# A change to a kernel

A Trainium2 kernel in raw Bass. Each change is traced through the code before it is run; then its result is given, and at the end why.

## The inputs

From the reference program:

~~~python
D_MODEL = 2048
BATCH = 1
SEQ = 128
DEPTH = 1
DEC_BATCH = 1
DEC_SEQ = 512
PAST_LEN = 128
GRID_W = 64
RW_HEADS = 16
RW_HEAD = 64
RW_DIM = RW_HEADS * RW_HEAD
DECAY_LORA = 64
AAA_LORA = 64
GATE_LORA = 128
RW_LN_EPS = 64e-5
HG_HEADS = 8
HG_DK = 128
HG_DV = 128
HG_KDIM = HG_HEADS * HG_DK
HG_VDIM = HG_HEADS * HG_DV
HG_CHUNK = 32
N_EXPERTS = 16
EXPERT_FF = 1024
CAPACITY_FACTOR = 2
NORM_EPS = 1e-6
N_MOD = 6
RW_COLS = 3 * RW_DIM + 2 * DECAY_LORA + 2 * AAA_LORA + GATE_LORA
HG_COLS = 3 * HG_KDIM + 2 * HG_VDIM
GATE_COLS = 2 * D_MODEL
IN_COLS = RW_COLS + HG_COLS + GATE_COLS
kernel_name = 'hybrid_rwkv7_hgrn2_ecmoe_diffusion_step'
_drawn_inputs = setup_inputs
def setup_inputs(seed: int = 0) -> dict:
    key = jax.random.key(seed)
    ks = iter(jax.random.split(key, 32))
    nrm = lambda shape, scale: jax.random.normal(next(ks), shape, jnp.float32) * scale
    uni = lambda shape, lo, hi: jax.random.uniform(next(ks), shape, jnp.float32, lo, hi)
    D = D_MODEL
    return {
        'x_prompt': nrm((BATCH, SEQ, D), 1.0),
        'x_sample': nrm((DEC_BATCH, DEC_SEQ, D), 1.0),
        'c': nrm((DEC_BATCH, D), 1.0),
        'state_rwkv': nrm((DEC_BATCH, DEPTH, 2, RW_HEADS, RW_HEAD, RW_HEAD), 0.5),
        'state_hgrn': nrm((DEC_BATCH, DEPTH, 2, HG_HEADS, HG_DK, HG_DV), 0.5),
        'c_ctx': nrm((D,), 1.0),
        'norm1_g': 1.0 + nrm((DEPTH, D), 0.02),
        'norm2_g': 1.0 + nrm((DEPTH, D), 0.02),
        'final_norm_g': 1.0 + nrm((D,), 0.02),
        'ada_w': nrm((DEPTH, D, N_MOD * D), D ** -0.5),
        'ada_b': nrm((DEPTH, N_MOD * D), 0.02),
        'w_in': nrm((DEPTH, D, IN_COLS), D ** -0.5),
        'rw_mu': uni((DEPTH, 2, RW_COLS), 0.0, 0.5),
        'rw_w0': uni((DEPTH, 2, RW_DIM), -5.0, 1.0),
        'rw_w2': nrm((DEPTH, 2, DECAY_LORA, RW_DIM), 0.5 * DECAY_LORA ** -0.5),
        'rw_a0': nrm((DEPTH, 2, RW_DIM), 0.5),
        'rw_a2': nrm((DEPTH, 2, AAA_LORA, RW_DIM), 0.5 * AAA_LORA ** -0.5),
        'rw_g2': nrm((DEPTH, GATE_LORA, RW_DIM), GATE_LORA ** -0.5),
        'rw_k_k': 0.85 + nrm((DEPTH, RW_DIM), 0.05),
        'rw_k_a': 1.0 + nrm((DEPTH, RW_DIM), 0.05),
        'rw_r_k': nrm((DEPTH, RW_HEADS, RW_HEAD), 0.1),
        'rw_ln_w': 1.0 + nrm((DEPTH, RW_DIM), 0.05),
        'rw_ln_b': nrm((DEPTH, RW_DIM), 0.02),
        'hg_lb': nrm((DEPTH + 1, 2, HG_KDIM), 1.0),
        'hg_norm_g': 1.0 + nrm((DEPTH, HG_VDIM), 0.02),
        'w_br_rwkv': nrm((DEPTH, RW_DIM, D), RW_DIM ** -0.5),
        'w_br_hgrn': nrm((DEPTH, HG_VDIM, D), HG_VDIM ** -0.5),
        'w_out': nrm((DEPTH, D, D), D ** -0.5),
        'moe_router': nrm((DEPTH, D, N_EXPERTS), D ** -0.5),
        'moe_w_gate': nrm((DEPTH, N_EXPERTS, D, EXPERT_FF), D ** -0.5),
        'moe_w_up': nrm((DEPTH, N_EXPERTS, D, EXPERT_FF), D ** -0.5),
        'moe_w_down': nrm((DEPTH, N_EXPERTS, EXPERT_FF, D), EXPERT_FF ** -0.5),
    }
def setup_inputs(seed=0):
    import zlib
    import numpy as np
    out = dict(_drawn_inputs(seed))
    spreads = {}
    factors = {'state_rwkv': 16.63,
     'state_hgrn': 8.0,
     'norm1_g': 2.673,
     'norm2_g': 3.02,
     'final_norm_g': 8.193,
     'rw_ln_w': 3.312,
     'rw_ln_b': 17.669,
     'hg_norm_g': 5.307}
    for name, (base, spread) in spreads.items():
        noise = np.random.default_rng([zlib.crc32(name.encode()), seed]).standard_normal(out[name].shape)
        drawn = base * np.exp(spread * noise) if base else spread * noise
        out[name] = jnp.asarray(drawn.astype(out[name].dtype))
    for name, factor in factors.items():
        out[name] = (out[name] * factor).astype(out[name].dtype)
    return out
~~~

## The kernel

This version passes the check below. Parts that the changes do not touch are left out, as marked.

~~~python
from contextlib import ExitStack, contextmanager
import math
import concourse.bass as bass
from concourse import mybir
P = 128
D = 2048
KT = D // P
NS, NP = 512, 128
T = NS + NP
TT = T // P
GRID_W = 64
RW_HEADS, RW_DIM = 16, 1024
PAIRS = RW_HEADS // 2
L = 64
NCH = T // L
BL = L // 2
HG_HEADS = 8
# ... lines 18 to 37 left out
    before = nc.snapshot_sems()
# ... lines 39 to 41 left out
def bcast(ap, n, axis):
    v = ap.unsqueeze(axis)
    shape = list(v.shape)
    shape[axis] = n
    return v.broadcast_to(shape)
def stage_modulation(nc, I, S):
    with ExitStack() as ctx:
        sb = lambda name, shape, dt=F32: ctx.enter_context(nc.sbuf_tensor(name, shape, dt))
# ... lines 50 to 58 left out
        part = [sb(f"part{i}", [P, 512]) for i in range(2)]
        cond, pick = S["cond"], S["pick"]
        ps = ctx.enter_context(nc.psum_tensor("psA", [P, 8, 512], F32))
# ... lines 62 to 108 left out
        def _(pool):
            C = S["consts"]
            steps = [0]
            def link(ins):
                steps[0] += 1
                ins.then_inc(s_id, 1)
                pool.wait_ge(s_id, steps[0])
# ... lines 116 to 178 left out
        def _(act):
            act.wait_ge(s_ptab, 3)
            nc.scalar.activation(th[:, :], S["ptab"][:, 0, C_S:C_S + 2 * KT], ACT.Tanh, scale=0.5).then_inc(s_th, 1)
            def copy(n):
# ... lines 183 to 185 left out
                nc.scalar.activation(part[n % 2][:, :], ps[:, n % BANKS, :], ACT.Copy).then_inc(s_part, 1)
# ... lines 187 to 194 left out
            nc.scalar.activation(std[:, :], ssq[:, :], ACT.Sqrt, scale=1.0 / D, bias=S["consts"]["eps"][:, 0:1]).then_inc(s_std, 1)
# ... lines 196 to 198 left out
        def _(dve):
            steps = [0]
            def link(ins):
                steps[0] += 1
                ins.then_inc(s_v, 1)
                dve.wait_ge(s_v, steps[0])
# ... lines 205 to 218 left out
            for i in range(4):
                js = slice(4 * i, 4 * i + 4)
                dve.wait_ge(s_mod, 2 * i + 2)
                for m in range(2):
                    c = KT * m + 4 * i
                    ins = nc.vector.tensor_tensor(modT[:, c:c + 4, :], ps[:, 3, 8 * m:8 * m + 8].rearrange("p (n s) -> p n s", s=2),
# ... lines 225 to 237 left out
GROUPS = ((0, 4), (4, 4), (8, 2))
HALF = T // 2
# ... lines 240 to 244 left out
def chunks(ap):
    return ap.rearrange("p (c l) -> p c l", l=L)
def make_masks(nc, pool, s_m, C):
    n = [0]
    def link(ins):
        n[0] += 1
        ins.then_inc(s_m, 1)
        pool.wait_ge(s_m, n[0])
    def sel(ap, op, base, pattern, cm):
        link(nc.gpsimd.affine_select(out=ap, in_=ap, compare_op=op, fill=0.0, base=base, pattern=pattern,
                                     channel_multiplier=cm))
    bd = C["bd"]
    link(nc.gpsimd.memset(bd[:, :, :, :], 1.0))
    sel(bd[:, 0], ALU.is_ge, 0, [[-L, 2], [0, L]], 1)
    sel(bd[:, 0], ALU.is_ge, L - 1, [[L, 2], [0, L]], -1)
# ... lines 260 to 266 stand in the diff
            sel(cm[q, 3 * d, :], ALU.is_gt, 0, p, cm_step)
            sel(cm[q, 3 * d + 1, :], ALU.is_gt, 0, p, cm_step)
            sel(cm[q, 3 * d + 2, :], ALU.is_ge, 0, p, cm_step)
    link(nc.gpsimd.memset(C["ci"][:, :], 0.0))
    for h in range(2):
        link(nc.gpsimd.affine_select(out=C["ci"][L * h:L * h + L, :], in_=C["ci"][L * h:L * h + L, :],
                                     compare_op=ALU.not_equal, fill=1.0, base=0, pattern=[[-1, L]],
# ... lines 274 to 283 left out
        link(nc.vector.scalar_tensor_tensor(out=o[:, :, 1:w], in0=r[:, :, 0:w - 1], scalar=mu0, in1=o[:, :, 1:w],
                                            op0=ALU.mult, op1=ALU.add))
        link(nc.vector.scalar_tensor_tensor(out=o[:, :, 0:w - 1], in0=r[:, :, 1:w], scalar=mu1, in1=o[:, :, 0:w - 1],
                                            op0=ALU.mult, op1=ALU.add))
# ... lines 288 to 293 left out
def stage_lora(nc, I, S):
    with ExitStack() as ctx:
        sb = lambda name, shape, dt=F32: ctx.enter_context(nc.sbuf_tensor(name, shape, dt))
# ... lines 297 to 300 left out
        ps = ctx.enter_context(nc.psum_tensor("psL", [P, 8, 512], F32))
# ... lines 302 to 323 left out
        def _(act):
            for i in range(3):
                act.wait_ge(s_p, i + 1)
                nc.scalar.activation(as_halves(raw[:, i, :]), half_view(ps, 2 * i), ACT.Copy).then_inc(s_raw, 1)
            act.wait_ge(s_mix, 1)
            nc.scalar.activation(lora[:, 0, :], lora[:, 0, :], ACT.Tanh).then_inc(s_th, 1)
            nc.scalar.activation(lora[:, 2, :], lora[:, 2, :], ACT.Tanh, scale=0.5).then_inc(s_th, 1)
# ... lines 331 to 333 left out
            def link(ins):
                steps[0] += 1
                ins.then_inc(s_v, 1)
                dve.wait_ge(s_v, steps[0])
# ... lines 338 to 347 left out
def stage_rwkv(nc, I, O, S):
    with ExitStack() as ctx:
        sb = lambda name, shape, dt=F32: ctx.enter_context(nc.sbuf_tensor(name, shape, dt))
        C = S["consts"]
        sems = {}
        def sem(name):
            if name not in sems:
                sems[name] = nc.alloc_semaphore("rw_" + name)
            return sems[name]
# ... lines 357 to 359 left out
        kk, kds, ysum, outr = (sb(n, [P, T]) for n in ("kk", "kds", "ysum", "outr"))
        t1, t2, t3, t4, t5 = (sb(f"t{i}", [P, T]) for i in range(1, 6))
        lor = sb("lorasum", [P, 2, 2, T])
        gate = [sb(f"gate{i}", [P, T]) for i in range(2)]
        t6, t7, t8 = (raw[:, i, :] for i in range(3))
# ... lines 365 to 378 stand in the diff
        block = ctx.enter_context(nc.Block())
        g2, lora, ci = [S["lw"][:, i] for i in range(2)], S["lora"], C["ci"]
        blockones = C["bd"][:, 0].rearrange("p g l -> p (g l)")
        def cols(b, n, width, at=0):
            return ps[:, b, at:at + n * width].rearrange("p (c l) -> p c l", l=width)
        order = [[c if c < 8 else c for c in range(NCH)], [7 - j for j in range(8)] + [9, 8]]
# ... lines 385 to 398 left out
        TILES = 3 + 7 * PAIRS - 3
        TILE = 2 * KT
        first_gate = lambda r: 3 + 7 * r
# ... lines 402 to 407 stand in the diff
        def _(sp):
            win = I["w_in"][0].rearrange("(k p) n -> p k n", p=P)
            for n in range(3, TILES):
# ... lines 411 to 425 left out
        def _(pool):
            for r in range(PAIRS):
                if r:
                    pool.wait_ge(sem("final_out"), 32 * r)
                for d in both:
                    pool.dma_start(s0[:, d, :], I["state_rwkv"][0, 0, d].rearrange("h v k -> (h v) k")[r * P:(r + 1) * P, :])\
                        .then_inc(sem("s0_in"), 16)
                def store_gate(i):
                    pool.wait_ge(sem("tile_taken"), first_gate(r) + i + 1)
# ... lines 435 to 446 left out
                for d in both:
                    for i, (q, at) in enumerate(zip(quarter, column)):
                        nc.gpsimd.tensor_copy(X[d][q, :, 0, at], X[d][q, :, 2, 0:BL]).then_inc(sem("tt_placed"), 1)
                    for i in far[d]:
                        nc.gpsimd.memset(X[d][quarter[i], :, 0, BL * d:BL * d + BL], 0.0).then_inc(sem("tt_placed"), 1)
# ... lines 452 to 462 left out
        def _(pe):
            W = lambda name, n: pe.wait_ge(sem(name), n)
            done = [0]
            def fill(count):
                for p in range(done[0], min(done[0] + count, TILES * TILE)):
                    n, i = divmod(p, TILE)
                    h, k = divmod(i, KT)
                    if i == 0:
                        pe.wait_ge(S["rw_in"][n % SLOTS], 16 * (n // SLOTS + 1))
                        if n >= 2:
                            W("tile_taken", n - 1)
                    mm = nc.tensor.matmul(ps[:, 2 * (n % 2) + h, 0:HALF], w[n % SLOTS][:, k, :], S["hT"][:, k, h * HALF:(h + 1) * HALF],
                                          start=(k == 0), stop=(k == KT - 1))
                    if i == TILE - 1:
                        mm.then_inc(sem("tile_done"), 1)
                    done[0] = p + 1
            def sums(lhsT, rhs, b):
                for h in range(2):
                    mm = nc.tensor.matmul(ps[:, b + h, 0:HALF], lhsT, rhs[:, h * HALF:(h + 1) * HALF], start=True, stop=True)
                return mm
            def heads(out, lhsT, rhs, start=True, stop=True, part=False, cross=0):
                for h in range(2):
                    q, at = (slice(L * i, L * i + L) for i in (h, h ^ cross))
                    mm = nc.tensor.matmul(out[at], lhsT[q], rhs[q], start=start, stop=stop, skip_group_check=part)
                return mm
# ... lines 488 to 514 stand in the diff
                    for c in cs:
                        for i, F in enumerate((Bc, Kc)):
                            for d in both:
                                mm = heads(cols(6 + d, n, P)[:, c - c0, i * L:(i + 1) * L], F[d][:, c, :], ci, cross=d)
                                if c == cs[-1] and i:
# ... lines 520 to 523 left out
                return mm
            def inverse(r):
                last = 6 * (r + 1)
                W("m_ready", last)
# ... lines 528 to 533 stand in the diff
                        for k, (c0, n) in enumerate(HALVES):
                            q = (i * 2 + d) * UNITS + k
                            if i:
                                W("inv_copied", inv_copied(r, q - 2 * UNITS))
                            if i >= 2:
                                W("inv_added", inv_added(r, q - 2 * UNITS))
                            for c in range(c0, c0 + n):
                                o = cols(4 + q % 4, n, 3 * BL)[:, c - c0, :]
# ... lines 542 to 560 left out
                for k, (c0, n) in enumerate(HALVES):
                    y, t = cols(4 + 2 * k, n, BL), cols(5 + 2 * k, n, BL)
                    for c in range(c0, c0 + n):
                        for d in both:
                            for i, j in zip(near[d], far[d]):
                                nc.tensor.matmul(y[quarter[i], c - c0, :], X[d][quarter[j], c, 0, BL * d:BL * d + BL],
                                                 X[d][quarter[j], c, 2, 0:BL], start=True, stop=True)
                        for d in both:
                            for i in near[d]:
# ... lines 570 to 626 stand in the diff
                W("y_added", 2 * r + 1)
            fill(3 * TILE)
            for r in range(PAIRS):
                pe.wait_ge(S["lw_in"][r % 2], 80 * (r // 2 + 1))
                if r:
                    W("round_done", r)
                    W("ln_root", r)
                for step in both:
# ... lines 635 to 647 left out
                for c in range(NCH):
                    mm = heads(ps[:, 6 + c // 8, (c % 8) * L:(c % 8 + 1) * L], mix[:, 2, c * L:(c + 1) * L], ci)
                mm.then_inc(sem("v_turned"), 1)
                fill(68)
                W("v_taken", r + 1)
                W("kk_max", r + 1)
                W("factors", 8 * r + 8)
# ... lines 655 to 663 stand in the diff
                W("y_added", 2 * r + 2)
                sums(blockones, ysum[:, :], 6).then_inc(sem("mean_sums"), 1)
                fill(8)
                W("bonus_ready", r + 1)
                sums(g2[r % 2][:, 2, :], lora[:, 2, :], 4).then_inc(sem("gate_sums"), 1)
                W("y_centred", r + 1)
                W("y_squares", r + 1)
                sums(blockones, t2[:, :], 6).then_inc(sem("var_sums"), 1)
                fill(first_gate(r + 1) * TILE - done[0])
        @block.scalar
        def _(act):
            W = lambda name, n: act.wait_ge(sem(name), n)
            A = nc.scalar.activation
            def take_raw(n, i, r):
# ... lines 678 to 680 left out
                A(as_halves(raw[:, i, :]), half_view(ps, 2 * (n % 2)), ACT.Copy).then_inc(sem("tile_taken"), 1)
            def take_gate(r, i):
# ... lines 683 to 686 left out
                A(as_halves(gate[i % 2][:, :]), half_view(ps, 2 * (n % 2)), ACT.Tanh, scale=0.5).then_inc(sem("tile_taken"), 1)
            for i in range(3):
                take_raw(i, i, 0)
            for r in range(PAIRS):
                last = r == PAIRS - 1
# ... lines 692 to 701 left out
                A(Vn[0][:, :, :].rearrange("p c l -> p (c l)"), ps[:, 6:8, :].rearrange("p a n -> p (a n)")[:, 0:T], ACT.Copy).then_inc(sem("v_taken"), 1)
                W("kk_max", r + 1)
                A(t4[:, :], t4[:, :], ACT.Sqrt).then_inc(sem("kk_root"), 1)
                for d in both:
                    W("logs", 2 * r + d + 1)
                    A(etot[d][:, :], tot[:, :], ACT.Exp).then_inc(sem("exps"), 1)
                    A(t6, t5[:, :], ACT.Exp).then_inc(sem("exps"), 1)
                    A(t7, t4[:, :], ACT.Exp).then_inc(sem("exps"), 1)
                    A(t8, t4[:, :], ACT.Exp, scale=-1.0).then_inc(sem("exps"), 1)
# ... lines 711 to 716 stand in the diff
                    for d in both:
                        for k, (c0, n) in enumerate(HALVES):
                            q = (i * 2 + d) * UNITS + k
# ... lines 720 to 725 left out
                            A(X[d][:, c0:c0 + n, 1, 0:w], cols(4 + q % 4, n, 3 * BL)[:, :, 0:w], ACT.Copy).then_inc(sem("inv_copied"), 1)
                if not last:
                    take_raw(first_gate(r) + 4, 0, r + 1)
                for k, (c0, n) in enumerate(HALVES):
# ... lines 730 to 739 stand in the diff
                if not last:
                    take_raw(first_gate(r) + 5, 1, r + 1)
                W("y_centred", r + 1)
                A(t2[:, :], t4[:, :], ACT.Square).then_inc(sem("y_squares"), 1)
                W("var_sums", r + 1)
                A(as_halves(t5[:, :]), half_view(ps, 6), ACT.Sqrt, scale=1.0 / L, bias=C["eps"][:, 1:2]).then_inc(sem("ln_root"), 1)
                if not last:
                    take_raw(first_gate(r) + 6, 2, r + 1)
        @block.vector
        def _(dve):
# ... lines 750 to 752 left out
            def link(ins):
                line[0] += 1
                ins.then_inc(sem("vector_line"), 1)
                W("vector_line", line[0])
            def did(ins, name, n):
                ins.then_inc(sem(name), 1)
                W(name, n)
            for r in range(PAIRS):
# ... lines 761 to 767 left out
                    W("tile_taken", i + 1 if r == 0 else first_gate(r) - 3 + i + 1)
# ... lines 769 to 777 left out
                for d in both:
# ... lines 779 to 800 left out
                    V.tensor_tensor(KR[d][:, :, 0, :], chunks(kk[:, :]), chunks(t6), ALU.mult).then_inc(sem("factors"), 1)
                    V.tensor_tensor(KR[d][:, :, 1, :], chunks(rT), chunks(t7), ALU.mult).then_inc(sem("factors"), 1)
                    V.tensor_tensor(Bc[d][:, :, :], chunks(l2), chunks(t8), ALU.mult).then_inc(sem("factors"), 1)
# ... lines 804 to 806 left out
                for h in both:
                    V.tensor_copy(Vn[1][L * (1 - h):L * (1 - h) + L, :, :], Vn[0][L * h:L * h + L, :, :]).then_inc(sem("v_crossed"), 1)
                for g, (c0, n) in enumerate(GROUPS):
                    cs = slice(c0, c0 + n)
                    two = lambda d, b: cols(b + d, n, P).rearrange("p c (g l) -> p c g l", g=2)
# ... lines 812 to 827 stand in the diff
                            q = (i * 2 + d) * UNITS + k
                            W("inv_sums", 2 * UNITS * LEV * r + q + 1)
                            if i < LEV - 1:
                                W("inv_copied", inv_copied(r, q))
                            if i > 1:
# ... lines 833 to 854 stand in the diff
                        if j == 8:
# ... lines 856 to 868 stand in the diff
                V.tensor_tensor(ysum[:, 0:NS], ysum[:, 0:NS], ps[:, 7, :], ALU.add).then_inc(sem("y_added"), 1)
                link(V.tensor_tensor(t1[:, :], kds[:, :], rT, ALU.mult))
                did(V.tensor_scalar(t1[:, :], t1[:, :], pp[:, 8:9], None, ALU.mult), "bonus_products", r + 1)
                for d in both:
                    W("final_turned", 2 * r + d + 1)
                    if r:
                        W("final_out", 32 * r)
# ... lines 876 to 896 left out
def stage_hgrn(nc, I, O, S):
    with ExitStack() as ctx:
        sb = lambda name, shape, dt=F32: ctx.enter_context(nc.sbuf_tensor(name, shape, dt))
        C = S["consts"]
        sems = {}
        def sem(name):
            if name not in sems:
                sems[name] = nc.alloc_semaphore("hg_" + name)
            return sems[name]
# ... lines 906 to 910 left out
        both = range(2)
# ... lines 912 to 927 left out
        ps = ctx.enter_context(nc.psum_tensor("psH", [P, 8, 512], F32))
        block = ctx.enter_context(nc.Block())
        wide = lambda b: ps[:, b:b + 2, :].rearrange("p a n -> p (a n)")[:, 0:T]
# ... lines 931 to 946 left out
        def _(sp):
            win = I["w_in"][0].rearrange("(k p) n -> p k n", p=P)
            s0 = lambda d: I["state_hgrn"][0, 0, d].rearrange("h k v -> (h k) v")
# ... lines 950 to 961 left out
            for r in range(HG_HEADS):
# ... lines 963 to 965 left out
                for d, c in ((0, 0), (1, TT - 2)):
                    sp.dma_start(st[d][:, c, :], s0(d)[r * P:(r + 1) * P, :]).then_inc(sem("s0_in"), 16)
# ... lines 968 to 983 left out
            def link(ins):
                n[0] += 1
                ins.then_inc(sem("mask_steps"), 1)
                pool.wait_ge(sem("mask_steps"), n[0])
# ... lines 988 to 1008 left out
        def _(pe):
# ... lines 1010 to 1012 left out
            def fill(count):
                for p in range(done[0], min(done[0] + count, TILES * TILE)):
                    n, k2 = divmod(p, TILE)
                    h, k = divmod(k2, KT)
                    r, i = divmod(n, HKINDS)
                    b = 2 * (n % 2)
                    if k2 == 0:
                        pe.wait_ge(w_in[i], 16 * (r + 1))
                        if n >= 2:
                            W("raw_taken", n - 1)
                    mm = nc.tensor.matmul(ps[:, b + h, 0:HALF], w[i][:, k, :], S["hT"][:, k, h * HALF:(h + 1) * HALF],
                                          start=(k == 0), stop=(k == KT - 1))
                    if k2 == TILE - 1:
                        mm.then_inc(sem("projected"), 1)
                    done[0] = p + 1
# ... lines 1028 to 1081 left out
        def _(act):
# ... lines 1083 to 1085 left out
            A(lbp[:, 0, :], lbp[:, 0, :], ACT.Tanh, scale=0.5).then_inc(sem("lb_tanh"), 1)
# ... lines 1087 to 1101 left out
            for r in range(HG_HEADS):
                last = r == HG_HEADS - 1
                W("v_turned", r + 1)
                A(vn[:, :, :].rearrange("p a b -> p (a b)"), wide(4), ACT.Copy).then_inc(sem("vn_ready"), 1)
                if not last:
                    take_raw(r + 1, range(3))
                for d in both:
                    W("k_turned", 2 * r + d + 1)
                    A(kn[d][:, :, :].rearrange("p a b -> p (a b)"), wide(4 + 2 * d), ACT.Copy).then_inc(sem("kn_ready"), 1)
# ... lines 1111 to 1113 left out
                A(osq[:, :], wide(4), ACT.Square).then_inc(sem("o_squares"), 1)
                W("norm_sums", r + 1)
                A(as_halves(rt[:, :]), half_view(ps, 6), ACT.Sqrt, scale=1.0 / P, bias=C["eps"][:, 0:1]).then_inc(sem("norm_root"), 1)
# ... lines 1117 to 1119 left out
        def _(dve):
# ... lines 1121 to 1126 left out
            def link(ins):
                step(ins)
                W("vector_line", line[0])
            def did(ins, name, n):
                ins.then_inc(sem(name), 1)
                W(name, n)
# ... lines 1133 to 1139 left out
            for r in range(HG_HEADS):
# ... lines 1141 to 1156 left out
                def scale(l):
# ... lines 1158 to 1225 left out
def stage_merge(nc, I, S):
    with ExitStack() as ctx:
        sb = lambda name, shape, dt=F32: ctx.enter_context(nc.sbuf_tensor(name, shape, dt))
# ... lines 1229 to 1233 left out
        part = [sb(f"mpart{i}", [P, 512]) for i in range(2)]
# ... lines 1235 to 1241 left out
        ps = ctx.enter_context(nc.psum_tensor("psM", [P, 8, 512], F32))
# ... lines 1243 to 1311 left out
        def _(act):
            for j in range(KT):
# ... lines 1314 to 1316 left out
                nc.scalar.activation(part[j % 2][:, :], ps[:, 6, :], ACT.Copy).then_inc(s_part, 1)
        @block.vector
        def _(dve):
            def mod(j):
# ... lines 1321 to 1331 left out
                nc.vector.tensor_tensor(modT[:, c:c + 4, :], ps[:, 7, 0:8].rearrange("p (n s) -> p n s", s=2),
                                        bcast(ptab[:, 0, c:c + 4], 2, 2), ALU.add).then_inc(s_modT, 1)
            for j in range(KT):
# ... lines 1335 to 1347 left out
                nc.vector.tensor_tensor(S["mergedT"][:, j, NS:T], th[s][:, 0, NS:T], th[s][:, 1, NS:T], ALU.add).then_inc(s_mix, 1)
# ... lines 1349 to 1352 left out
            nc.vector.scalar_tensor_tensor(out=S["A2"][:, :, :], in0=modT[:, 4 * KT:5 * KT, :], scalar=1.0,
                                           in1=bcast(ptab[:, 2, G2:G2 + KT], 2, 2), op0=ALU.add, op1=ALU.mult).then_inc(s_A2, 1)
            dve.wait_ge(s_mix, KT)
            dve.wait_ge(s_A2, 1)
def stage_out_norm(nc, I, S):
    with ExitStack() as ctx:
        sb = lambda name, shape, dt=F32: ctx.enter_context(nc.sbuf_tensor(name, shape, dt))
# ... lines 1360 to 1365 left out
        wr, part = sb("wr", [P, KT, 32]), sb("rpart", [P, P])
# ... lines 1367 to 1369 left out
        ps = ctx.enter_context(nc.psum_tensor("psO", [P, 8, 512], F32))
# ... lines 1371 to 1381 left out
        bank = lambda n, t: (5 * n + t) % 8 if n < LAST else (7, 0)[t % 2]
        uses = [(n, t) for n in range(NG) for t in range(TT)]
        order = {u: i for i, u in enumerate(uses)}
# ... lines 1385 to 1420 left out
        def _(pe):
# ... lines 1422 to 1449 left out
            def logits(t):
                pe.wait_ge(s_rc, t + 1)
                nc.tensor.matmul(ps[:, 6, t * NE:(t + 1) * NE], part[:, :], S["pick16"][:, :], start=True, stop=True).then_inc(s_lg, 1)
# ... lines 1453 to 1488 left out
        def _(act):
# ... lines 1490 to 1496 left out
            def halves(t):
                s = 0 if t < TT - 1 else 1
                act.wait_ge(s_ht, t + 1)
                for k in range(8):
                    A(h2T[:, k, t * P:(t + 1) * P], ps[:, 1 + k // 4, (k % 4) * P:(k % 4 + 1) * P], ACT.Identity,
                      scale=A2[:, k, s:s + 1], bias=modT[:, 3 * KT + k, s:s + 1]).then_inc(s_h2a, 1)
            def copy(t):
# ... lines 1504 to 1506 left out
                A(part[:, :], ps[:, 5, 0:P], ACT.Copy).then_inc(s_rc, 1)
# ... lines 1508 to 1510 left out
            for t in range(TT):
                squares(LAST, t)
                act.wait_ge(s_v, t + 1)
                A(root[:, t:t + 1], var[:, t:t + 1], ACT.Sqrt, scale=1.0 / D, bias=S["consts"]["eps"][:, 0:1]).then_inc(s_root, 1)
# ... lines 1515 to 1524 left out
        def _(dve):
# ... lines 1526 to 1537 left out
            def norm(t):
                dve.wait_ge(s_q, order[LAST, t] + 1)
# ... lines 1540 to 1569 left out
            def link(ins):
                steps[0] += 1
                ins.then_inc(s_v, 1)
                dve.wait_ge(s_v, steps[0])
# ... lines 1574 to 1576 left out
            V.tensor_tensor(ex[:, :, :], lg, bcast(mx[:, :], NE, 2), ALU.subtract).then_inc(s_lr, 1)
# ... lines 1578 to 1585 left out
def expert_order():
    gate_up = lambda e: [("gu", e, k, g) for k in range(KT // KC) for g in range(2)]
    down = lambda e: [("dn", e, m, 0) for m in range(FF // P)]
    order = gate_up(0)
    for e in range(1, NE):
        order = order + gate_up(e) + down(e - 1)
# ... lines 1592 to 1607 left out
def stage_experts(nc, I, S):
    with ExitStack() as ctx:
        sb = lambda name, shape, dt=F32: ctx.enter_context(nc.sbuf_tensor(name, shape, dt))
# ... lines 1611 to 1618 left out
        order = expert_order()
# ... lines 1620 to 1634 left out
        ps = ctx.enter_context(nc.psum_tensor("psE", [P, 8, 512], F32))
# ... lines 1636 to 1655 left out
            def link(ins):
                steps[0] += 1
                ins.then_inc(s_oh, 1)
                pool.wait_ge(s_oh, steps[0])
# ... lines 1660 to 1690 left out
        def _(pe):
            ident = S["consts"]["ident"]
            T = nc.tensor.transpose
# ... lines 1694 to 1794 left out
        def _(act):
            A = nc.scalar.activation
            for e in range(NE):
                act.wait_ge(s_gus, e + 1)
                A(hid[:, :], ps[:, 0, :], ACT.Tanh, scale=0.5).then_inc(s_tanh, 1)
# ... lines 1800 to 1807 left out
        def _(dve):
# ... lines 1809 to 1811 left out
            def link(ins):
                steps[0] += 1
                ins.then_inc(s_v, 1)
                dve.wait_ge(s_v, steps[0])
# ... lines 1816 to 1830 left out
            def silu(e):
# ... lines 1832 to 1836 left out
                for c, (h, _, _, b, at, n) in enumerate(parts):
                    dve.wait_ge(s_vs, 2 * e + c + 1)
                    last = V.tensor_tensor(h[:, :], h[:, :], ps[:, b, at:at + n], ALU.mult)
# ... lines 1840 to 1888 left out
        sb = lambda name, shape, dt=F32: ctx.enter_context(nc.sbuf_tensor(name, shape, dt))
# ... lines 1890 to 1928 left out
def build_layer(nc, I, O):
    with ExitStack() as ctx:
        sb = lambda name, shape, dt=F32: ctx.enter_context(nc.sbuf_tensor(name, shape, dt))
        S = {"consts": {"ident": sb("ident", [P, P]), "bd": sb("bdmask", [P, 1, 2, L]), "cm": sb("cmask", [P, 6, L]),
                        "ci": sb("cident", [P, L]), "ns": sb("nstart", [P, T]), "ones": sb("ones", [P, P]), "eps": sb("epsv", [P, 2])},
# ... lines 1934 to 1938 left out
             "outr": nc.dram_tensor("outr_scratch", (PAIRS, P, T), F32, kind="Internal").ap(),
# ... lines 1940 to 1946 left out
        with nc.sbuf_tensor("hT", [P, KT, T], F32) as hT, nc.sbuf_tensor("slot0", [P, KT, P], F32) as w0,\
                nc.sbuf_tensor("slot1", [P, KT, P], F32) as w1, nc.sbuf_tensor("slot2", [P, KT, P], F32) as w2:
            S["hT"], S["slots"] = hT, [w0, w1, w2]
            with nc.sbuf_tensor("lora", [P, 3, T], F32) as lora, nc.sbuf_tensor("lw", [P, 2, 3, P], F32) as lw:
# ... lines 1951 to 1974 left out
def kernel(**inputs):
# ... lines 1976 to 1979 left out
    arrays, I, O = {}, {}, {}
    for name in _INS:
        a = _np.ascontiguousarray(inputs[name])
        arrays[f"in_{name}"] = a
        I[name] = nc.dram_tensor(f"in_{name}", a.shape, F32, kind="ExternalInput").ap()
# ... lines 1985 to 1989 left out
~~~

## The check

Each version is built for the chip and then run in the instruction-level simulator with its race detector on. The run must end, and the outputs must be finite and agree with the reference within bounds. A version can fail by a data race, a semaphore race, a deadlock, NaN or inf, wrong values, a read of memory that it has not written, or a refusal by the build. The simulator fills memory that was never written with NaN and refuses most reads of bytes that still belong to an earlier tile.

## Change 1, to the kernel above

~~~diff
--- before.py
+++ after.py
@@ -260,7 +260,7 @@
     cm = C["cm"]
     link(nc.gpsimd.memset(cm[:, :, :], 1.0))
     for d in range(2):
-        link(nc.gpsimd.memset(cm[:, 3 * d, :], -1.0))
+        link(nc.gpsimd.memset(cm[:, 3 * d:3 * d + 2, :], -1.0))
     for h in range(2):
         q = slice(L * h, L * h + L)
         for d, (p, cm_step) in enumerate((([[1, L]], -1), ([[-1, L]], 1))):
@@ -365,14 +365,16 @@
         pp, dp, tot = sb("pp", [P, 15]), sb("dp", [P, 9]), sb("tot", [P, NCH])
         both = range(2)
         KR, BK = ([sb(f"{n}{d}", [P, NCH, 2, L]) for d in both] for n in ("KR", "BK"))
-        Bc, Kc = ([sb(f"{n}{d}", [P, NCH, L]) for d in both] for n in ("Bc", "Kc"))
-        AR = [sb(f"AR{d}", [P, NCH, 2, L]) for d in both]
-        X = [sb(f"X{d}", [P, NCH, 4, L]) for d in both]
-        Ak, Rk = ([AR[d][:, :, i, :] for d in both] for i in range(2))
+        BC = WZ = [sb(f"BC{d}", [P, NCH, 2, L]) for d in both]
+        Bc, Kc = ([BC[d][:, :, i, :] for d in both] for i in range(2))
+        Rk = [sb(f"Rk{d}", [P, NCH, L]) for d in both]
+        KT_ = [chunks(t[:, :]) for t in (t4, t5)]
+        X = [sb(f"X{d}", [P, NCH, 5, L]) for d in both]
         Rb = [X[d][:, :, 3, :] for d in both]
+        AT = [X[d][:, :, 4, :] for d in both]
         etot = [sb(f"etot{d}", [P, NCH]) for d in both]
         Sc = [sb(f"Sc{d}", [P, 2, L]) for d in both]
-        Ec, nR, cSA = ([sb(f"{n}{d}", [P, L]) for d in both] for n in ("Ec", "nR", "cSA"))
+        Ec, cSA = ([sb(f"{n}{d}", [P, L]) for d in both] for n in ("Ec", "cSA"))
         Vn = [sb(f"Vn{d}", [P, NCH, L]) for d in both]
         s0 = sout = sb("s0", [P, 2, L])
         ps = ctx.enter_context(nc.psum_tensor("psR", [P, 8, 512], F32))
@@ -402,6 +404,10 @@
         scan_bank = lambda r, d, j: (4 if j % 2 == 0 else 2 * (1 - r % 2)) + d
         scan_part = lambda r, d, j, i: ps[:, scan_bank(r, d, j), i * L:(i + 1) * L]
         late_bank = lambda r: 2 * (r % 2)
+        SETS = [GROUPS, (GROUPS[1], GROUPS[0], GROUPS[2])]
+        set_bank = lambda r, d, g: (4, 2 * (1 - r % 2), 6)[g] + d
+        ends = lambda j: j != 7 and j != 9
+        decays = lambda r, j: 9 * r + sum(1 for i in range(j) if ends(i)) + 1
         inv_copied = lambda r, q: r * INV + q + 1
         inv_added = lambda r, q: r * INV + q + 1 - 2 * UNITS
         @block.sync
@@ -488,27 +494,36 @@
             def grams(r):
                 for g, (c0, n) in enumerate(GROUPS):
                     u = 2 * (3 * r + g)
-                    factor = lambda d, c: KR[d][:, c].rearrange("p g l -> p (g l)")
                     cs = range(c0, c0 + n)
+                    wide = lambda t, d, c: t[d][:, c].rearrange("p g l -> p (g l)")
                     if u:
                         W("g3_taken", u)
                     for c in cs:
                         for d in both:
-                            mm = heads(cols(4 + d, n, P)[:, c - c0, :], Bc[d][:, c, :], factor(d, c), cross=d)
+                            mm = heads(cols(4 + d, n, P)[:, c - c0, :], Bc[d][:, c, :], wide(KR, d, c), cross=d)
                             if c == cs[-1]:
                                 mm.then_inc(sem("g1"), 1)
                     if u:
                         W("bk_taken", u)
                     for c in cs:
                         for d in both:
-                            mm = heads(cols(6 + d, n, P)[:, c - c0, :], Kc[d][:, c, :], factor(d, c))
+                            mm = heads(cols(6 + d, n, L)[:, c - c0, :], Kc[d][:, c, :], KR[d][:, c, 1, :])
                             if c == cs[-1]:
                                 mm.then_inc(sem("g2"), 1)
+                    if g == 0:
+                        W("tile_taken", first_gate(r) + 2)
+                    else:
+                        W("kr_taken", u)
+                    for c in cs:
+                        for d in both:
+                            mm = heads(cols(late_bank(r) + d, n, L)[:, c - c0, :], KR[d][:, c, 0, :], ci, cross=d)
+                            if c == cs[-1]:
+                                mm.then_inc(sem("kr_turned"), 1)
                     fill(2 if g < 2 else 1)
                     W("m_ready", u + 2)
                     for c in cs:
                         for d in both:
-                            mm = heads(cols(4 + d, n, L)[:, c - c0, :], KR[d][:, c, 0, :], Bc[d][:, c, :], cross=d)
+                            mm = heads(cols(4 + d, n, P)[:, c - c0, :], KR[d][:, c, 0, :], wide(BC, d, c), cross=d)
                             if c == cs[-1]:
                                 mm.then_inc(sem("g3"), 1)
                     W("g2_taken", u + 2)
@@ -528,6 +543,7 @@
                 W("g2_taken", last)
                 W("g3_taken", last)
                 W("bk_taken", last)
+                W("kr_taken", last)
                 W("tt_begun", 4 * last)
                 for i in range(LEV):
                     for d in both:
@@ -570,57 +586,64 @@
                                 mm = nc.tensor.matmul(t[quarter[i], c - c0, :], X[d][quarter[i], c, 2, 0:BL], ci[quarter[i], column[i]],
                                                       start=True, stop=True)
                     mm.then_inc(sem("far_sums"), 1)
-                fill(5)
+                fill(4)
                 W("far_taken", UNITS * (r + 1))
+                W("s0_in", 32 * (r + 1))
+                for d in both:
+                    heads(ps[:, 7, 256 + d * L:256 + (d + 1) * L], s0[:, d, :], ci).then_inc(sem("s0_turned"), 1)
                 for c in range(NCH):
                     mm = blocks(cols(6, NCH, BL)[:, c, :], lambda j: YT[quarter[j], c, 1, :], lambda j: YT[quarter[j], c, 0, :])
                 mm.then_inc(sem("corner"), 1)
-            def scan(r):
+            def through_inverse(r):
                 W("tt_placed", 12 * (r + 1))
                 W("corner_placed", 4 * (r + 1))
-                W("s0_in", 32 * (r + 1))
+                for d in both:
+                    W(f"state_ready{d}", 11 * r + 1)
                 W("tile_taken", min(first_gate(r) + 5, TILES))
+                for g in range(3):
+                    for d in both:
+                        c0, n = SETS[d][g]
+                        for c in range(c0, c0 + n):
+                            o = cols(set_bank(r, d, g), n, P)[:, c - c0, :]
+                            heads(o[:, 0:L], KT_[d][:, c, :], X[d][:, c, 0, :], cross=d)
+                            mm = heads(o[:, L:P], AT[d][:, c, :], X[d][:, c, 0, :], cross=d)
+                        mm.then_inc(sem(f"wz_sums{d}"), 1)
+            def scan(r):
                 W("v_crossed", 2 * (r + 1))
+                for d in both:
+                    W(f"wz_taken{d}", 3 * (r + 1))
                 def sums_of(d, j):
                     c = order[d][j]
                     return ps[:, 6 + d, c * L:(c + 1) * L] if c < 8 else ps[:, late_bank(r) + d, HALF + (c - 8) * L:HALF + (c - 7) * L]
                 def from_values(j):
                     for d in (1, 0):
-                        heads(scan_part(r, d, j, 1), Ak[d][:, order[d][j], :], Vn[0][:, order[d][j], :], stop=j == 8, part=True, cross=d)
+                        mm = heads(scan_part(r, d, j, 2), WZ[d][:, order[d][j], 1, :], Vn[0][:, order[d][j], :], stop=j == 8, part=True, cross=d)
+                        if j == 8:
+                            mm.then_inc(sem(f"sa_sums{d}"), 1)
                     for d in (1, 0):
-                        mm = heads(scan_part(r, d, j, 0), BK[d][:, order[d][j], 1, :], Vn[d][:, order[d][j], :], start=False, stop=False, part=True, cross=d)
-                        if j == 8:
-                            mm.then_inc(sem(f"r_sums{d}"), 1)
+                        heads(scan_part(r, d, j, 0), BK[d][:, order[d][j], 1, :], Vn[d][:, order[d][j], :], start=False, stop=False, part=True, cross=d)
                 def causal(d, j):
                     c = order[d][j]
                     heads(sums_of(d, j), Vn[0][:, c, :], Rk[d][:, c, :], start=j == 0, stop=False, part=True)
                     if j != 8:
                         heads(sums_of(d, j), Sc[d][:, j % 2, :], KR[d][:, c, 1, :], start=False, stop=False, part=True)
-                for d in both:
-                    heads(scan_part(r, d, 1, 0), s0[:, d, :], ci).then_inc(sem("s0_turned"), 1)
                 from_values(0)
                 for j in range(NCH):
-                    q = j % 2
-                    hs = j != 8
                     for d in both:
                         W(f"state_ready{d}", 11 * r + j + 1)
-                        if hs:
-                            heads(scan_part(r, d, j, 1), KR[d][:, order[d][j], 0, :], Sc[d][:, q, :], start=False, part=True, cross=d)\
-                                .then_inc(sem(f"r_sums{d}"), 1)
-                    causal(0, j)
+                        if j != 8:
+                            heads(scan_part(r, d, j, 2), WZ[d][:, order[d][j], 0, :], Sc[d][:, j % 2, :], start=False, part=True, cross=d)\
+                                .then_inc(sem(f"sa_sums{d}"), 1)
                     for d in both:
-                        W(f"nr_ready{d}", 10 * r + j + 1)
-                        heads(scan_part(r, d, j, 2), X[d][:, order[d][j], 0, :], nR[d], start=False, part=True).then_inc(sem(f"sa_sums{d}"), 1)
-                        if d == 0:
-                            causal(1, j)
-                    if j + 1 < NCH:
-                        from_values(j + 1)
+                        causal(d, j)
                     for d in both:
                         W(f"sa_ready{d}", 10 * r + j + 1)
                         heads(scan_part(r, d, j, 0), BK[d][:, order[d][j], 0, :], cSA[d], start=False, part=True, cross=d)\
                             .then_inc(sem(f"state_sums{d}"), 1)
                     for d in both:
                         heads(sums_of(d, j), cSA[d], Rb[d][:, order[d][j], :], start=False, part=True, cross=d).then_inc(sem("y_sums"), 1)
+                    if j + 1 < NCH:
+                        from_values(j + 1)
                 for d in both:
                     W(f"state_ready{d}", 11 * r + 11)
                     heads(ps[:, 4 + d, 0:L], Sc[d][:, 0, :], ci).then_inc(sem("final_turned"), 1)
@@ -655,9 +678,11 @@
                 grams(r)
                 fill(3)
                 inverse(r)
+                fill(3)
+                through_inverse(r)
                 fill(4)
                 scan(r)
-                fill(10)
+                fill(8)
                 W("final_taken", 2 * r + 2)
                 W("bonus_products", r + 1)
                 sums(blockones, t1[:, :], 4).then_inc(sem("bonus_sums"), 1)
@@ -711,6 +736,9 @@
                     take_gate(r, d)
                 for g, (c0, n) in enumerate(GROUPS):
                     for d in both:
+                        W("kr_turned", (3 * r + g) * 2 + d + 1)
+                        A(KT_[d][:, c0:c0 + n, :], cols(late_bank(r) + d, n, L), ACT.Copy, scale=-1.0).then_inc(sem("kr_taken"), 1)
+                    for d in both:
                         W("bk_turned", (3 * r + g) * 2 + d + 1)
                         A(BK[d][:, c0:c0 + n].rearrange("p c g l -> p (c g l)"), ps[:, 6 + d, 0:n * P], ACT.Copy).then_inc(sem("bk_taken"), 1)
                 for i in range(LEV - 1):
@@ -730,10 +758,20 @@
                     W("far_sums", UNITS * r + k + 1)
                     A(YT[:, c0:c0 + n], ps[:, 4 + 2 * k:6 + 2 * k, 0:n * BL].rearrange("p g (c l) -> p c g l", c=n), ACT.Copy)\
                         .then_inc(sem("far_taken"), 1)
+                def decay(d, j):
+                    W(f"state_ready{d}", 11 * r + j + 1)
+                    A(Ec[d][:, :], Sc[d][:, j % 2, :], ACT.Copy, scale=etot[d][:, order[d][j]:order[d][j] + 1]).then_inc(sem(f"decayed{d}"), 1)
+                for d in both:
+                    decay(d, 0)
+                for g, (c0, n) in enumerate(SETS[0]):
+                    W("wz_sums0", 3 * r + g + 1)
+                    A(WZ[0][:, c0:c0 + n].rearrange("p c g l -> p (c g l)"), ps[:, set_bank(r, 0, g), 0:n * P], ACT.Copy).then_inc(sem("wz_taken0"), 1)
                 for j in range(NCH):
-                    for d in both:
-                        W(f"r_sums{d}", 10 * r + j + 1)
-                        A(nR[d][:, :], scan_part(r, d, j, 1), ACT.Copy, scale=-1.0).then_inc(sem(f"nr_ready{d}"), 1)
+                    W("sa_sums1", 10 * r + j + 1)
+                    A(cSA[1][:, :], scan_part(r, 1, j, 2), ACT.Copy).then_inc(sem("sa_ready1"), 1)
+                    if ends(j):
+                        for d in both:
+                            decay(d, j + 1)
                 W("y_sums", 20 * r + 20)
                 A(ysum[:, NS:T], ps[:, late_bank(r), HALF:HALF + NP], ACT.Copy).then_inc(sem("y_taken"), 1)
                 A(ysum[:, 0:NS], ps[:, 6, :], ACT.Copy).then_inc(sem("y_taken"), 1)
@@ -812,16 +850,17 @@
                     for d in both:
                         u = (3 * r + g) * 2 + d + 1
                         W("g1", u)
-                        V.tensor_tensor(X[d][:, cs].rearrange("p c (a b) l -> p c a b l", b=2)[:, :, :, 1, :], two(d, 4),
+                        V.tensor_tensor(X[d][:, cs, 1:4:2, :], two(d, 4),
                                         bcast(C["cm"][:, 3 * d:3 * d + 3:2], n, 1), ALU.mult).then_inc(sem("m_ready"), 1)
                     for d in both:
                         u = (3 * r + g) * 2 + d + 1
                         W("g2", u)
-                        V.tensor_tensor(AR[d][:, cs], two(d, 6), bcast(C["cm"][:, 3 * d + 1:3 * d + 3], n, 1), ALU.mult).then_inc(sem("g2_taken"), 1)
+                        V.tensor_tensor(Rk[d][:, cs, :], cols(6 + d, n, L), bcast(C["cm"][:, 3 * d + 2], n, 1), ALU.mult).then_inc(sem("g2_taken"), 1)
                     for d in both:
                         u = (3 * r + g) * 2 + d + 1
                         W("g3", u)
-                        V.tensor_tensor(X[d][:, cs, 0, :], cols(4 + d, n, L), bcast(C["cm"][:, 3 * (1 - d)], n, 1), ALU.mult).then_inc(sem("g3_taken"), 1)
+                        V.tensor_tensor(X[d][:, cs, 0:5:4, :], two(d, 4),
+                                        bcast(C["cm"][:, 3 * (1 - d):3 * (1 - d) + 2], n, 1), ALU.mult).then_inc(sem("g3_taken"), 1)
                 for i in range(1, LEV):
                     for d in both:
                         for k, (c0, n) in enumerate(HALVES):
@@ -833,22 +872,21 @@
                                 W("inv_added", inv_added(r, q - 2 * UNITS))
                             V.tensor_tensor(X[d][:, c0:c0 + n, 2, 0:BL], X[d][:, c0:c0 + n, 2, 0:BL], cols(4 + q % 4, n, 3 * BL)[:, :, L:3 * BL],
                                             ALU.add).then_inc(sem("inv_added"), 1)
+                for d in both:
+                    W("s0_turned", 2 * r + d + 1)
+                    V.tensor_copy(Sc[d][:, 0, :], ps[:, 7, 256 + d * L:256 + (d + 1) * L]).then_inc(sem(f"state_ready{d}"), 1)
                 W("corner", r + 1)
                 for d in both:
                     for i in near[d]:
                         V.tensor_copy(X[d][quarter[i], :, 0, BL * (1 - d):BL * (1 - d) + BL], cols(6, NCH, BL)[quarter[i]])\
                             .then_inc(sem("corner_placed"), 1)
-                for d in both:
-                    W("s0_turned", 2 * r + d + 1)
-                    did(V.tensor_copy(Sc[d][:, 0, :], scan_part(r, d, 1, 0)), f"state_ready{d}", 11 * r + 1)
-                for d in both:
-                    c = order[d][0]
-                    link(V.tensor_scalar(Ec[d][:, :], Sc[d][:, 0, :], etot[d][:, c:c + 1], None, ALU.mult))
+                for g, (c0, n) in enumerate(SETS[1]):
+                    W("wz_sums1", 3 * r + g + 1)
+                    V.tensor_copy(WZ[1][:, c0:c0 + n].rearrange("p c g l -> p (c g l)"), ps[:, set_bank(r, 1, g), 0:n * P]).then_inc(sem("wz_taken1"), 1)
                 for j in range(NCH):
                     q = (j + 1) % 2
-                    for d in both:
-                        W(f"sa_sums{d}", 10 * r + j + 1)
-                        V.tensor_copy(cSA[d][:, :], scan_part(r, d, j, 2)).then_inc(sem(f"sa_ready{d}"), 1)
+                    W("sa_sums0", 10 * r + j + 1)
+                    V.tensor_copy(cSA[0][:, :], scan_part(r, 0, j, 2)).then_inc(sem("sa_ready0"), 1)
                     for d in both:
                         c = order[d][j]
                         W(f"state_sums{d}", 10 * r + j + 1)
@@ -856,13 +894,9 @@
                             V.tensor_scalar(Sc[d][:, q, :], scan_part(r, d, j, 0), etot[d][:, c:c + 1], None, ALU.mult)\
                                 .then_inc(sem(f"state_ready{d}"), 1)
                         else:
+                            W(f"decayed{d}", decays(r, j))
                             V.scalar_tensor_tensor(out=Sc[d][:, q, :], in0=scan_part(r, d, j, 0), scalar=etot[d][:, c:c + 1], in1=Ec[d][:, :],
                                                    op0=ALU.mult, op1=ALU.add).then_inc(sem(f"state_ready{d}"), 1)
-                    if j != 9 and j != 7:
-                        for d in both:
-                            c = order[d][j + 1]
-                            W(f"state_ready{d}", 11 * r + j + 2)
-                            link(V.tensor_scalar(Ec[d][:, :], Sc[d][:, q, :], etot[d][:, c:c + 1], None, ALU.mult))
                 W("y_taken", 2 * r + 1)
                 V.tensor_tensor(ysum[:, NS:T], ysum[:, NS:T], ps[:, late_bank(r) + 1, HALF:HALF + NP], ALU.add).then_inc(sem("y_added"), 1)
                 W("y_taken", 2 * r + 2)
~~~

### Trace

1. The diff, hunk by hunk.
 - Masks: planes 3d and 3d+1 of `cm` now start at -1.
 - Buffers: `BC` replaces `Bc`/`Kc` and doubles as `WZ`. `Rk` stands alone, `KT_` views `t4`/`t5`, `X` gains slot 4 (`AT`), and `AR` and `nR` go.
 - Helpers: `SETS`, `set_bank`, `ends`, `decays`.
 - PE grams: narrower g2, new `kr_turned` in `late_bank`, wider g3. PE inverse: waits on `kr_taken`, turns `s0` into bank 7.
 - PE: new `through_inverse`. The scan drops the nR step and moves `from_values`. Fills become 4, 3, 4, 8.
 - ACT: `KT_` copies, `decay`, `WZ[0]`, `cSA[1]`. DVE: slots 0 and 4, `Rk`, earlier state copy, `WZ[1]`, `cSA[0]`.

2. Space, bytes per partition. `BC` is 2·10·2·64·4 = 10240, equal to the old four `Bc`/`Kc`. `AR` frees 10240; `Rk` takes 5120, slot 4 takes 5120, and `nR` frees 512. The net is -512, so space closes.

3. Algebra and partitions. Old: nR = -(Ak·V + KR·S), then X0·nR. New: `KT_` is the turned KR scaled by -1, and `AT` is masked by plane 3(1-d)+1, which is now -1 and strict. `W[k,t']` sums `KT_[t,k]·X0[t,t']`, and `Z[s,t']` sums `AT[t,s]·X0[t,t']`. Used as lhsT against Sc and Vn they give the same sum, signs included. With `cross=d`, X0, `AT` and `KT_` all land in the crossed half for d=1. `through_inverse` crosses back, and part 2 crosses again as `cSA` needs. Slices `1:4:2` and `0:5:4` select slots 1,3 and 0,4. The algebra holds.

4. Grams. Group 0 waits `tile_taken` first_gate(r)+2, for r=0 count 5, so tile 4 in banks 0,1 is read: that is late_bank(0). Groups 1 and 2 wait `kr_taken` 6r+2 and 6r+4, and ACT gives two per group. g3 needs n·128 = 512 columns at most, one bank, after `m_ready` has read bank 4+d. `fill(68)` plus the earlier 96 reaches 4 products into tile 5 (banks 2,3) if the omitted lines 635-647 hold no fill; those lines are left out. The inverse waits `kr_taken` 6(r+1) before its own fills.

5. Can ACT overwrite `t4`/`t5` too early? The `t7`, `t8` and `t6` exponentials read them earlier on ACT, and `kr_turned` follows `factors` 8r+8. Lines 804-806 are left out, so a later DVE read there cannot be excluded. The next printed uses (`y_centred`, `t4` squares, `t5` root) come after the scan, when PE has finished with `KT_`.

6. `WZ` over `BC`. The last Bc/Kc reads are g1-g3 and `bk_turned`, earlier on PE than `wz_sums`; the Trainium skill's TensorE page says matmuls complete in program order. Scan waits `wz_taken{d}` 3(r+1), three copies per round. DVE's next-round BC writes follow its `state_sums` waits, which follow PE's WZ reads.

7. Banks of `through_inverse`, r=0: sets at 4, 2, 6 plus d. `tile_taken` count 8 means tile 7 (banks 2,3) is read. `state_ready` 1 frees bank 7, `corner_placed` frees bank 6. The neighbouring fills belong to tile 8, banks 0,1. Fill totals: old 5+4+10 = 19, new 4+3+4+8 = 19. At scan start the lead grows from 9 to 11, within a 32-product tile if it began near 5 (step 11).

8. Decay counts. ACT does decay 0 plus one per j outside 7 and 9: nine per round. `decays(0,0)`=1, `decays(0,7)`=8, `decays(0,9)`=9. j=8 takes the branch without Ec. Decay j+1 waits `state_ready` 11r+j+2, so DVE has read the old Ec; DVE overwrites Sc[j%2] only after the decay that read it, by its `decayed` wait. At j=8, ACT copies cSA[1], PE then makes state sums, DVE raises `state_ready`, and decay 9 runs: no cycle.

9. Semaphores in the scan. `sa_sums{d}` rises nine times in the loop and once in `from_values(8)`: ten. `state_ready` rises 11 per round, all from DVE. Starting order: PE turns s0, DVE copies Sc then places corners, ACT decays, PE runs W/Z, both copy. PE waits only on things already reachable, so no deadlock. cSA of j is read by the `y_sums` matmul before PE can raise `sa_sums` for j+1, also with j+1=8.

10. Is there a bank conflict? `s0_turned` now puts both d into bank 7, columns 256-319 and 320-383. DVE wakes at 2r+1 and may read d=0 while PE writes d=1. Also, `from_values(8)` raises `sa_sums1` on part 2, then PE writes part 0 of the same bank 5 while ACT, with no decay after j=7, copies part 2. The old code raised `r_sums` after part 0. The bytes differ, but the Trainium skill's PSUM page says a collision covers bank and quadrant whatever the columns, and that the chip raises an error. On hardware both are real hazards.

11. Does the check see such overlaps? The old code answers by count. Tile 8 must be complete before PE's `W("y_squares", r + 1)`, because ACT takes it before the square. Fills from the end of the far sums to there are 5+4+10+8 = 27 of 32, so at least 5 came earlier. The old `fill(10)` after scan therefore starts no earlier than product 14 of tile 8, reaching late_bank+1, columns 0:320. Nothing orders it with DVE's `y_added` read of late_bank+1 at columns 320:448, and ten 320-column matmuls last long enough to overlap. That version passes, which points to a check that tolerates disjoint columns in one bank. This is inference about the detector, not proof.

12. Accumulation bits. Part 2 starts the bank in both halves, then part 0 with `start=False` overwrites clear bits. Late-bank columns 320 and up are untouched by `kr_turned` (at most 256 columns), so j=8 still finds clear bits.

13. Operand legality. `ACT.Copy` with a [P,1] `scale`: the Trainium skill says scale may be a per-partition pointer. `cSA[1]` and `WZ[0]` are PSUM reads by ACT. Other uses of `AR`, `Ak` or `nR` in omitted lines are unseen; net four more semaphores cannot be totalled.

14. Weighing. Every byte-level order and count closes. The riskiest accesses are the same-bank ones of step 10, bank 7 and bank 5; step 11 suggests the check lets disjoint columns through. The forecast is a pass, with a bank-conflict report as the main alternative.

Verdict before the run: it passes the check (chance of passing: 69 in 100).

### Result

The version failed with a data race.

~~~text
PsumBankConflict: PSUM bank conflict (core 0): DVE READ(psR) and the earlier PE WRITE(psR) both use PSUM bank 7, partitions 0-31, and nothing orders them: the earlier instruction is PE instruction #1689 and engine DVE is only synchronized with PE instructions through #1688.
Prior Instruction I-2930 :  PE Matmult out=[dt.float32@psR_set+3904:[[4096, 64], [1, 64]]] in=[dt.float32@cident_set:[[64, 64], [1, 64]], dt.float32@s0_set+64:[[128, 64], [1, 64]]] start_tensor_calc=True stop_tensor_calc=True tile_size=(64, 64) tile_position=(0, 0) 
Current Instruction I-17770 : DVE TensorCopy wait:S[rw_s0_turned]>=1 out=[dt.float32@Sc0_set:[[128, 128], [1, 64]]] in=[dt.float32@psR_set+3840:[[4096, 128], [1, 64]]]  update:S[rw_state_ready0]++1
~~~

## Trying a fix

Step 10 found it: DVE at rw_s0_turned>=1 reads bank 7 beside PE #1689. This repair is to end both s0 turns before either copy, and part 0 before sa_sums. Disjoint columns count, so passing old fill(10) likely began tile 9; two more products before scan would enter scan's banks.

~~~diff
--- before.py
+++ after.py
@@ -618,9 +618,9 @@
                 def from_values(j):
                     for d in (1, 0):
-                        mm = heads(scan_part(r, d, j, 2), WZ[d][:, order[d][j], 1, :], Vn[0][:, order[d][j], :], stop=j == 8, part=True, cross=d)
+                        heads(scan_part(r, d, j, 2), WZ[d][:, order[d][j], 1, :], Vn[0][:, order[d][j], :], stop=j == 8, part=True, cross=d)
+                    for d in (1, 0):
+                        mm = heads(scan_part(r, d, j, 0), BK[d][:, order[d][j], 1, :], Vn[d][:, order[d][j], :], start=False, stop=False, part=True, cross=d)
                         if j == 8:
                             mm.then_inc(sem(f"sa_sums{d}"), 1)
-                    for d in (1, 0):
-                        heads(scan_part(r, d, j, 0), BK[d][:, order[d][j], 1, :], Vn[d][:, order[d][j], :], start=False, stop=False, part=True, cross=d)
                 def causal(d, j):
                     c = order[d][j]
@@ -681,7 +681,7 @@
                 fill(3)
                 through_inverse(r)
-                fill(4)
+                fill(2)
                 scan(r)
-                fill(8)
+                fill(10)
                 W("final_taken", 2 * r + 2)
                 W("bonus_products", r + 1)
@@ -874,5 +874,5 @@
                                             ALU.add).then_inc(sem("inv_added"), 1)
                 for d in both:
-                    W("s0_turned", 2 * r + d + 1)
+                    W("s0_turned", 2 * r + 2)
                     V.tensor_copy(Sc[d][:, 0, :], ps[:, 7, 256 + d * L:256 + (d + 1) * L]).then_inc(sem(f"state_ready{d}"), 1)
                 W("corner", r + 1)
~~~

Both turns precede corner and need no DVE answer, so the count 2r+2 is reachable. At j=8 the increment follows the last write to its bank, still ten per round. Fills 4+3+2 equal the old 5+4 before scan, and fill(10) returns, so tile positions there match the passing kernel. Space is unchanged. The remaining risk is a later fault in the new scan, hidden so far, above all one resting on left-out lines; a pass remains likelier. Chance of passing: 78 in 100.

The patched version failed with a data race.

~~~text
PsumBankConflict: PSUM bank conflict (core 0): PE WRITE(psR) and the earlier PE WRITE(psR) both use PSUM bank 7, partitions 64-95, and nothing orders them: the earlier instruction is PE instruction #1835 and engine PE is only synchronized with PE instructions through #1827. PSUM collision: two Tensor Engine matmuls from different row tiles (stationary operands at SBUF partitions 64 and 0, tiling mode 64x64) write the same PSUM bank quadrant (partitions 64-127 and 64-127) without ordering. The PE array runs different row tiles of one tiling mode concurrently; on trn2 this is NRT error 1004 (PSUM_COLLISION) at 4 or more fp32 columns per matmul and silently wrong sums at 1-2 columns. Order the two with a semaphore wait, or put them on different banks. (neuron-cc's scheduler fences such pairs, in a pass concourse does not run; Tile serializes the accesses to each PSUM bank.)
[cut]
~~~

### A second try, on top of the first

The run shows the first fault gone and another one, hidden by it, now in view. Two PE matmuls from row tiles 64 and 0 write bank 7, partitions 64-95. After #1827, the last `sa_sums1` matmul, come four matmuls of `causal(0, 0)` and four of `causal(1, 0)`, ending at #1835. The `y_sums` matmul of d=1 then crosses rows 0 into partitions 64-127, but `sa_ready1` covers only #1827. The old scan issued `causal(1, j)` before `sa_sums1`, and behind `nr_ready0`, which also covered the previous `y_sums`; the new loop lost both orders. So `causal(1, j+1)` has the same slip against `y_sums` of j. The d=0 `y_sums` increment follows `causal(1, j)`, so waiting on that semaphore supplies both orders, also at j=8. The message is cut.

~~~diff
--- before.py
+++ after.py
@@ -635,6 +635,7 @@
                             heads(scan_part(r, d, j, 2), WZ[d][:, order[d][j], 0, :], Sc[d][:, j % 2, :], start=False, part=True, cross=d)\
                                 .then_inc(sem(f"sa_sums{d}"), 1)
-                    for d in both:
-                        causal(d, j)
+                    causal(0, j)
+                    W("y_sums", 20 * r + 2 * j)
+                    causal(1, j)
                     for d in both:
                         W(f"sa_ready{d}", 10 * r + j + 1)
@@ -642,4 +643,5 @@
                             .then_inc(sem(f"state_sums{d}"), 1)
                     for d in both:
+                        W("y_sums", 20 * r + 2 * j + d)
                         heads(sums_of(d, j), cSA[d], Rb[d][:, order[d][j], :], start=False, part=True, cross=d).then_inc(sem("y_sums"), 1)
                     if j + 1 < NCH:
~~~

Each step raises `y_sums` twice, so 20r+2j ends the previous step and one more covers `causal(1, j)`. PE has issued every increment it waits for, hence no deadlock and no new semaphore. Within a round, other d=1 bank changes between crossed and straight `heads` products wait on `wz_taken1`, `state_ready1` or the gram copies. What remains is a hidden fault later in the scan or around the fills, where left-out lines fix the tile position; a pass is likelier. Chance of passing: 83 in 100.

The patched version passed the check.

The run confirms both orders: two turns before either state copy, and `y_sums` waits between crossed and straight products; it was not run on a chip. The patch cures both faults. The first try's reading that "passing old fill(10) likely began tile 9" guessed at left-out lines and is unsupported: `W("y_added", 2 * r + 1)` orders that fill. Its claim that "two more products before scan would enter scan's banks" rests on the same left-out lines and is unsupported too. The second try's words that `nr_ready0` "also covered the previous `y_sums`" do not hold at j=8: there `r_sums0` came from `from_values(8)`, issued before the `y_sums` of j=7. That does no harm, because `causal(1, 8)` writes `late_bank(r) + 1` and the `y_sums` of j=7 wrote bank 7; for the same reason the slip it names for `causal(1, j+1)` is absent at j=7. No run tested the fill edits or the moved `sa_sums` alone.

## Why change 1 failed

Step 10 had the first fault; the rule that decides it is the PSUM page's: two engines must be kept apart by bank and quadrant, not by address. The original kernel had the same per-d wait, but its target was `scan_part(r, d, 1, 0)`, in bank 2·(1-r%2)+d, so the two directions used separate banks.

The second fault lies within PE. By the same page, TensorE writes from different row tiles of one tiling mode must not meet in one bank and quadrant. Completion in program order does not keep them apart while they run. For d=1 the crossed and the straight products put different row tiles on the same output partitions, so a semaphore wait that covers the earlier product, or an explicit drain, must stand between them, or they must go to different banks.

Neither failing version was run on a chip. By that page an actual overlap raises an error there: a reader mostly gets wrong data, and two such TensorE writes of 64 columns are error 1004.

The trace in hindsight. Step 10 found the first pair and quoted the right rule. Step 11 then talked it away.

That step assumed the old kernel already passed with an unordered overlap, saying nothing orders `fill(10)` with the `y_added` read of `late_bank(r) + 1`. That is false. `scan` ends with `W("y_added", 2 * r + 1)`, printed in the kernel just after the diff's hunk and left unchanged by it. The first `y_added` increment of each round comes from that very read, so PE waits for it before the fill. No evidence of a tolerant checker was left, and step 14's pass rested on it.

The second hazard of step 10 stands by the code, though no run reported it: `from_values(8)` raises `sa_sums1` on part 2 and then writes part 0 of bank 5, while ACT may copy part 2. It holds for d=0 in bank 4 with DVE too. The patched version raises `sa_sums` on the part 0 matmul, so it does not have it.

The trace missed the row tiles. Step 1 noted that the scan "drops the nR step and moves `from_values`", but no step asked which order between PE's own writes that step had supplied. Step 14's "Every byte-level order and count closes" is therefore false: `causal(1, j)` and the d=1 `y_sums` matmul write the same bytes from different row tiles with no wait between them that covers `causal(1, j)`.

To carry over. When a change packs results for two directions into one PSUM bank, check that a reader's wait covers the last PE write issued there before PE waits for the reader, in every quadrant of the bank that the reader touches, not just in its columns. Before inferring a tolerant checker from passing code, search for the wait that orders the supposed overlap. When a change removes a round trip between engines, check which PE writes from different row tiles to one bank and quadrant it had kept apart.
